# A change to a kernel

A Trainium2 kernel in Tile. Each change is traced through the code before it is run; then its result is given, and at the end why.

## The inputs

From the reference program:

~~~python
D_MODEL = 1024
BATCH = 1
SEQ = 512
DEPTH = 2
DEC_BATCH = 8
DEC_SEQ = 1
PAST_LEN = 4096
PAGE_SIZE = 128
N_MIXERS = 2
N_CHUNK_LAYERS = (DEPTH + N_MIXERS - 1) // N_MIXERS
N_DELTA_LAYERS = DEPTH // N_MIXERS
CHUNK = 128
D_A = 2 * D_MODEL
H_A = 8
HD_A = D_A // H_A
H_B = 8
DK = 128
DV = 128
KEY_DIM = H_B * DK
VAL_DIM = H_B * DV
QKV_DIM = 2 * KEY_DIM + VAL_DIM
B_IN_DIM = QKV_DIM + VAL_DIM + 2 * H_B
CONV_W = 4
DELTA_CHUNK = 64
D_FF = ((8 * D_MODEL + 3 * 256 - 1) // (3 * 256)) * 256
EPS = 1e-6
kernel_name = "hybrid_chunkmlp_gdn_decode_step"
_drawn_inputs = setup_inputs
def setup_inputs(seed: int = 0) -> dict:
    key = jax.random.key(seed)
    ks = jax.random.split(key, 24)
    f32 = jnp.float32
    NA, NB = N_CHUNK_LAYERS, N_DELTA_LAYERS
    def nrm(k, shape, scale):
        return jax.random.normal(k, shape, f32) * scale
    def gain(k, shape):
        return 1.0 + 0.05 * jax.random.normal(k, shape, f32)
    dt = jnp.exp(jax.random.uniform(ks[16], (NB, H_B), f32, math.log(1e-3), math.log(1e-1)))
    return {
        'x_prompt': nrm(ks[0], (BATCH, SEQ, D_MODEL), 1.0),
        'x_sample': nrm(ks[1], (DEC_BATCH, DEC_SEQ, D_MODEL), 1.0),
        'state_delta': nrm(ks[2], (NB, DEC_BATCH, H_B, DK, DV), 0.1),
        'state_conv': nrm(ks[3], (NB, DEC_BATCH, CONV_W - 1, QKV_DIM), 1.0),
        'norm_mix': gain(ks[4], (DEPTH, D_MODEL)),
        'norm_ffn': gain(ks[5], (DEPTH, D_MODEL)),
        'norm_final': gain(ks[6], (D_MODEL,)),
        'a_w_in': nrm(ks[7], (NA, D_MODEL, 2 * D_A), D_MODEL ** -0.5),
        'a_v_norm': gain(ks[8], (NA, D_A)),
        'a_w_spatial': nrm(ks[9], (NA, H_A, CHUNK, CHUNK), 0.5 * CHUNK ** -0.5),
        'a_b_spatial': 1.0 + 0.1 * jax.random.normal(ks[10], (NA, H_A, CHUNK), f32),
        'a_w_out': nrm(ks[11], (NA, D_A, D_MODEL), 0.5 * D_A ** -0.5),
        'b_w_in': nrm(ks[12], (NB, D_MODEL, B_IN_DIM), D_MODEL ** -0.5),
        'b_w_conv': nrm(ks[13], (NB, CONV_W, QKV_DIM), CONV_W ** -0.5),
        'b_a_log': jnp.log(jax.random.uniform(ks[14], (NB, H_B), f32, 1.0, 16.0)),
        'b_dt_bias': dt + jnp.log(-jnp.expm1(-dt)),
        'b_o_norm': gain(ks[15], (NB, DV)),
        'b_w_out': nrm(ks[17], (NB, VAL_DIM, D_MODEL), 0.5 * VAL_DIM ** -0.5),
        'ffn_w_in': nrm(ks[18], (DEPTH, D_MODEL, 2 * D_FF), D_MODEL ** -0.5),
        'ffn_w_out': nrm(ks[19], (DEPTH, D_FF, D_MODEL), 0.5 * D_FF ** -0.5),
    }
def setup_inputs(seed=0):
    import zlib
    import numpy as np
    out = dict(_drawn_inputs(seed))
    spreads = {}
    factors = {'b_o_norm': 3.707}
    for name, (base, spread) in spreads.items():
        noise = np.random.default_rng([zlib.crc32(name.encode()), seed]).standard_normal(out[name].shape)
        drawn = base * np.exp(spread * noise) if base else spread * noise
        out[name] = __import__('jax').numpy.asarray(drawn.astype(out[name].dtype))
    for name, factor in factors.items():
        out[name] = (out[name] * factor).astype(out[name].dtype)
    return out
~~~

## The kernel

This version passes the check below.

~~~python
from contextlib import ExitStack
import concourse.bass as bass
import concourse.tile as tile
from concourse import mybir
from concourse.masks import make_identity
from concourse._compat import with_exitstack
F32 = mybir.dt.float32
F32R = mybir.dt.float32r
I32 = mybir.dt.int32
AF = mybir.ActivationFunctionType
ALU = mybir.AluOpType
PSUM = bass.MemoryType.PSUM
P = 128
D = 1024
KD = D // P
DA = 2048
DFF = 2816
NF = DFF // P
H = 8
C = 128
NCH = 4
T = 512
NS = 8
TT = T + NS
QKV = 3072
GATE0 = 3072
BA0 = 4096
EPS = 1e-6
EARLY = 2
BIG = 1e30
HALF = ((0, 256), (256, 264))
PARTS = (((0, P), (P, P)), ((0, P), (P, P), (2 * P, NS)))
@with_exitstack
def trunk(
    ctx, tc,
    x_in, st_delta, st_conv, g_mix, g_ffn, g_fin,
    a_w_in, a_gv, a_wsT, a_b, a_w00, a_b00, a_w_out,
    b_w_in, b_w_ba, b_wc, b_alog, b_dtb, b_go, b_w_out,
    f_w_in, f_w_out,
    y_a, y_b, nd_prompt, nd_sample, cv_new, cv_old, chunk_v,
):
    nc = tc.nc
    cst = ctx.enter_context(tc.tile_pool(name="cst", bufs=1))
    big = ctx.enter_context(tc.tile_pool(name="big", bufs=1))
    wraw = ctx.enter_context(tc.tile_pool(name="wraw", bufs=3))
    wspl = ctx.enter_context(tc.tile_pool(name="wspl", bufs=3))
    t1p = ctx.enter_context(tc.tile_pool(name="t1p", bufs=6))
    t2p = ctx.enter_context(tc.tile_pool(name="t2p", bufs=6))
    sm = ctx.enter_context(tc.tile_pool(name="sm", bufs=2))
    sc = ctx.enter_context(tc.tile_pool(name="sc", bufs=3))
    mmp = ctx.enter_context(tc.tile_pool(name="mmp", bufs=3, space=PSUM))
    axp = ctx.enter_context(tc.tile_pool(name="axp", bufs=3, space=PSUM))
    sxp = ctx.enter_context(tc.tile_pool(name="sxp", bufs=2, space=PSUM))
    uid = [0]
    def nm(s):
        uid[0] += 1
        return f"{s}{uid[0]}"
    def region(i, shape, name, dt=F32):
        return big.tile(shape, dt, tag=f"R{i}", name=nm(name))
    def t1(shape=(P, 264)):
        return t1p.tile(list(shape), F32, tag="t1", name=nm("t1_"))
    def t2(shape=(P, 528)):
        return t2p.tile(list(shape), F32, tag="t2", name=nm("t2_"))
    def small(shape, name):
        return sm.tile(list(shape), F32, tag=name, name=nm(name))
    def mmps():
        return mmp.tile([P, 512], F32, tag="mm", name=nm("mm"))
    def axps():
        return axp.tile([P, 512], F32, tag="ax", name=nm("ax"))
    def sxps():
        return sxp.tile([P, 512], F32, tag="sx", name=nm("sx"))
    def sc2():
        return sc.tile([P, 4, P], F32, tag="sc2", name=nm("sc2_"))
    V, S, G, PE = nc.vector, nc.scalar, nc.gpsimd, nc.tensor
    ones = cst.tile([P, P], F32, name="ones")
    G.memset(ones, 1.0)
    warm = cst.tile([P, 1], F32, name="warm")
    S.activation(warm, ones[:, 0:1], AF.Gelu_apprx_tanh)
    ident = cst.tile([P, P], F32, name="ident")
    make_identity(nc, ident)
    def const_load(ap, shape, name):
        t = cst.tile(list(shape), F32, name=name)
        nc.sync.dma_start(t, ap)
        return t
    def rsqrt(s, n, p=P):
        if n <= 32:
            y = sm.tile([P, 32], F32, tag="rs_y", name=nm("rs_y"), bufs=4)[:p, :n]
            u = sm.tile([P, 32], F32, tag="rs_u", name=nm("rs_u"))[:p, :n]
        else:
            y, u = t1()[:p, :n], t1()[:p, :n]
        yi = y.bitcast(I32)
        V.tensor_scalar(yi, s.bitcast(I32), 1, None, ALU.logical_shift_right)
        V.tensor_scalar(yi, yi, -1, 0x5F1FFFF9, ALU.mult, ALU.add)
        V.scalar_tensor_tensor(u, y, -0.375 * 0.703952253, y, ALU.mult, ALU.mult)
        V.tensor_tensor(u, u, s, ALU.mult)
        V.scalar_tensor_tensor(y, u, 0.375 * 0.703952253 * 2.38924456, y, ALU.add, ALU.mult)
        V.scalar_tensor_tensor(u, y, 64.0 / 9.0, y, ALU.mult, ALU.mult)
        V.tensor_tensor(u, u, s, ALU.mult)
        V.scalar_tensor_tensor(u, u, -10.0 / 3.0, u, ALU.add, ALU.mult)
        V.scalar_tensor_tensor(y, u, 5.0, y, ALU.add, ALU.mult)
        return y
    def load_raw(src, nk, parts=1):
        raw = wraw.tile([P, 8, P], F32, tag="raw", name=nm("raw"))
        n = nk // parts
        for i in range(0, nk, n):
            nc.sync.dma_start(raw[:, i:i + n, :], src[:, i:i + n, :])
        return raw
    def split_w(raw, nk, eng=None, parts=1):
        w = wspl.tile([P, 2, 8, P], F32R, tag="wsp", name=nm("wsp"))
        n = nk // parts
        for i in range(0, nk, n):
            r, hi = raw[:, i:i + n, :], w[:, 0, i:i + n, :]
            S.copy(hi, r)
            (eng or V).tensor_tensor(w[:, 1, i:i + n, :], r, hi.bitcast(F32), ALU.subtract)
        return w
    def weights(src, nk=KD, eng=None):
        return split_w(load_raw(src, nk), nk, eng)
    steps = {}
    done = [0]
    def after(n, step):
        steps.setdefault(done[0] + n, []).append(step)
    def mm3(w, nk, act, h):
        ps = products(w, nk, act, h)
        done[0] += 1
        for step in steps.pop(done[0], ()):
            step()
        return ps
    def pin(ins):
        tc.keep_in_program_order(ins)
    def products(w, nk, act, h):
        c0, n = HALF[h]
        ps = mmps()
        i, last = 0, 3 * nk - 1
        for k in range(nk):
            for a, b in ((0, 0), (0, 1), (1, 0)):
                PE.matmul(ps[:, :n], lhsT=w[:, a, k, :], rhs=act[b][:, k, c0:c0 + n], start=(i == 0), stop=(i == last))
                i += 1
        return ps
    def split_act(tmp, act, k, c0, n, eng=None):
        hi = act[0][:, k, c0:c0 + n]
        S.copy(hi, tmp)
        (eng or G).tensor_tensor(act[1][:, k, c0:c0 + n], tmp, hi.bitcast(F32), ALU.subtract)
    class Norm:
        def __init__(self):
            self.acc = sm.tile([P, TT], F32, tag="sqacc", name=nm("sqacc"), bufs=1)
            self.r = None
            self.rest = {}
        def add(self, x, k, h, eng=None, split=False):
            c0, n = HALF[h]
            a = self.acc[:, c0:c0 + n]
            if k == 0:
                S.activation(a, x[:, k, c0:c0 + n], AF.Square)
            else:
                t = t1()[:, :n]
                S.activation(t, x[:, k, c0:c0 + n], AF.Square)
                if split and k == KD - 1:
                    self.rest[h] = t
                    return
                (eng or G).tensor_tensor(a, a, t, ALU.add)
        def factors(self, h):
            c0, n = HALF[h]
            ps = axps()
            s = small([P, 3], "nrm_s")
            G.memset(s, 1.0)
            for i, (o, w) in enumerate(PARTS[h]):
                rest = self.rest.get(h)
                pin(PE.matmul(ps[:w, i:i + 1], lhsT=self.acc[:, c0 + o:c0 + o + w], rhs=ones[:, 0:1], start=True, stop=rest is None))
                if rest is not None:
                    pin(PE.matmul(ps[:w, i:i + 1], lhsT=rest[:, o:o + w], rhs=ones[:, 0:1], start=False, stop=True))
            V.tensor_scalar(s[:, 0:2], ps[:, 0:2], 1.0 / D, EPS, ALU.mult, ALU.add)
            if h:
                V.tensor_scalar(s[:NS, 2:3], ps[:NS, 2:3], 1.0 / D, EPS, ALU.mult, ALU.add)
            return rsqrt(s, 3)
        def finish(self, h, at=1):
            c0, n = HALF[h]
            dg = []
            def reduce():
                r = self.factors(h)
                for i, (o, w) in enumerate(PARTS[h]):
                    dg.append(t1()[:w, :w])
                    V.tensor_scalar(dg[i], ident[:w, :w], r[:w, i:i + 1], None, ALU.mult)
            def spread():
                rb = axps()
                for i, (o, w) in enumerate(PARTS[h]):
                    pin(
                        PE.matmul(rb[:, o:o + w], lhsT=ones[:w, :], rhs=dg[i], start=True, stop=True))
                if self.r is None:
                    self.r = sm.tile([P, TT], F32, tag="rbc", name=nm("rbc"), bufs=1)
                S.copy(self.r[:, c0:c0 + n], rb[:, :n])
            after(at, reduce)
            after(at + 1, spread)
        def scaled(self, ps, h):
            c0, n = HALF[h]
            t = t1()[:, :n]
            V.tensor_tensor(t, ps[:, :n], self.r[:, c0:c0 + n], ALU.mult)
            return t
    class Feed:
        def __init__(self, x, gain, regions, name, after=None):
            self.x, self.gain, self.regions, self.name, self.after = x, gain, regions, name, after
            self.act = self.norm = None
        def __call__(self, k, h, eng=None):
            self.split(k, h)
            self.square(k, h, eng)
        def split(self, k, h):
            if self.act is None:
                self.act = act_pair(*self.regions, self.name)
                self.norm = Norm()
            c0, n = HALF[h]
            xs = self.x[:, k, c0:c0 + n]
            hi = self.act[0][:, k, c0:c0 + n]
            gk = self.gain[:, k:k + 1]
            S.activation(hi, xs, AF.Copy, scale=gk)
            V.scalar_tensor_tensor(self.act[1][:, k, c0:c0 + n], xs, gk, hi.bitcast(F32), ALU.mult, ALU.subtract)
            if self.after:
                self.after(k, h)
        def square(self, k, h, eng=None, at=1):
            self.norm.add(self.x, k, h, V if k >= 6 else eng)
            if k == KD - 1:
                self.norm.finish(h, at)
    def act_pair(i, j, name):
        return (region(i, [P, 8, TT], name + "h", F32R), region(j, [P, 8, TT], name + "l", F32R))
    def out_proj(w_out, k0, nk, act, x, xin=None, then=None, early=((), ()), halves=(0, 1), tail=2):
        ws, first = dict(early[0]), dict(early[1])
        order = [(j, h) for h in range(2) for j in ws] + [(n, h) for n in range(len(ws), 8 - tail) for h in range(2)]
        for j, h in order + [(j, h) for h in halves for j in range(8 - tail, 8)]:
            if j not in ws:
                ws[j] = weights(w_out[j][:, k0:k0 + nk, :], nk, G if then and j >= 6 else V)
            c0, w = HALF[h]
            ps = mm3(ws[j], nk, act, h) if h or j not in first else first[j]
            dst = x[:, j, c0:c0 + w]
            V.tensor_tensor(dst, ps[:, :w], (xin(j)[:, c0:c0 + w] if xin else dst), ALU.add)
            if then:
                then(j, h)
    ps = mmps()
    for i in range(14):
        PE.matmul(ps[:, :P], lhsT=ones, rhs=ones, start=True, stop=True)
    x = region(0, [P, KD, TT], "x")
    gmix = const_load(g_mix, (P, 2, KD), "gmix")
    raw0 = []
    for h in range(2):
        c0, n = HALF[h]
        for q in range(0, KD, 2):
            nc.sync.dma_start(x[:, q:q + 2, c0:c0 + n], x_in[:, q:q + 2, c0:c0 + n])
            if (h, q) in ((0, 0), (0, 6)):
                raw0.append(load_raw(a_w_in[16 + len(raw0)], KD, 2 if q == 0 else 1))
    gv = const_load(a_gv, (P, 16), "gv")
    w00 = const_load(a_w00.partition_broadcast(P), (P, 16), "w00")
    b00 = const_load(a_b00.partition_broadcast(P), (P, 16), "b00")
    gffn = const_load(g_ffn, (P, 2, KD), "gffn")
    gfin = const_load(g_fin, (P, KD), "gfin")
    feed = Feed(x, gmix[:, 0], (1, 2), "hn")
    w0 = []
    for h in range(2):
        for k in range(KD):
            if k in (1, 7) and not h:
                w0.append(split_w(raw0[len(w0)], KD, V, 2 if k == 1 else 1))
            feed.split(k, h)
    hn, norm = feed.act, feed.norm
    misc = region(7, [P, 4160], "misc")
    wsT = misc[:, 0:1024].rearrange("p (g t) -> p g t", g=8)
    bb = misc[:, 1024:2048].rearrange("p (g t) -> p g t", g=8)
    wsm = misc[:, 2048:3072].rearrange("p (g t) -> p g t", g=8)
    nc.sync.dma_start(wsm, a_wsT)
    nc.sync.dma_start(bb, a_b.partition_broadcast(P))
    G.affine_select(wsT, wsm, [[0, 8], [1, C]], ALU.is_ge, 0.0, base=0, channel_multiplier=-1)
    vtm = [region(5, [P, 2, DA], "vtmA"), region(6, [P, 2, DA], "vtmB")]
    vs = misc[:, 3072:3200].rearrange("p (n b) -> p n b", n=16)
    ssv = small([P, 8, NCH], "ssv")
    def transposed(u, vf):
        for j in range(2):
            G.tensor_copy(vs[:, 2 * u + j, :], vf[j][:, T:TT])
        for c in range(NCH):
            ps = axps()
            for j in range(2):
                PE.transpose(ps[:, j * P:(j + 1) * P], vf[j][:, c * C:(c + 1) * C], ident)
            dst = vtm[c // 2][:, c % 2, u * 256:(u + 1) * 256]
            V.tensor_copy(dst, ps[:, :256])
            S.activation(t1()[:, :256], ps[:, :256], AF.Square, accum_out=ssv[:, u, c:c + 1])
    for u in range(8):
        ws = [weights(a_w_in[16 + 2 * u + j], eng=G if u == 1 else V) if u else w0[j] for j in range(2)]
        vf = [t2(), t2()]
        order = ((0, 0), (1, 0), (0, 1), (1, 1))
        for j, h in order:
            c0, nn = HALF[h]
            ps = mm3(ws[j], KD, hn, h)
            if u > 1:
                S.activation(vf[j][:, c0:c0 + nn], norm.scaled(ps, h), AF.Gelu_apprx_tanh)
            else:
                V.tensor_copy(vf[j][:, c0:c0 + nn], ps[:, :nn])
        if not u:
            for h in range(2):
                for k in range(KD):
                    feed.square(k, h, V, 1 + 2 * h)
            vf0 = vf
            continue
        if u == 1:
            for v in (vf0, vf):
                for j, h in order:
                    c0, nn = HALF[h]
                    f = v[j][:, c0:c0 + nn]
                    V.tensor_tensor(f, f, norm.r[:, c0:c0 + nn], ALU.mult)
                    S.activation(f, f, AF.Gelu_apprx_tanh)
            transposed(0, vf0)
        transposed(u, vf)
    sv = small([P, NCH], "sv")
    V.tensor_reduce(sv, ssv.rearrange("p u c -> p c u"), mybir.AxisListType.X, ALU.add)
    V.tensor_scalar(sv, sv, 1.0 / DA, EPS, ALU.mult, ALU.add)
    rv = rsqrt(sv, NCH)
    for c in range(NCH):
        v_c = vtm[c // 2][:, c % 2, :]
        if c % 2:
            S.activation(v_c, v_c, AF.Copy, scale=rv[:, c:c + 1])
        else:
            V.tensor_scalar(v_c, v_c, rv[:, c:c + 1], None, ALU.mult)
    sq16 = t1()[:, :128].rearrange("p (n b) -> p n b", n=16)
    G.tensor_tensor(sq16, vs, vs, ALU.mult)
    svs = small([P, NS], "svs")
    V.tensor_reduce(svs, sq16.rearrange("p n b -> p b n"), mybir.AxisListType.X, ALU.add)
    ps = axps()
    PE.matmul(ps[:, :NS], lhsT=ones, rhs=svs, start=True, stop=True)
    V.tensor_scalar(svs, ps[:, :NS], 1.0 / DA, EPS, ALU.mult, ALU.add)
    rvs = rsqrt(svs, NS)
    G.tensor_tensor(vs, vs, rvs[:, None, :].to_broadcast((P, 16, NS)), ALU.mult)
    G.tensor_tensor(vs, vs, gv[:, :, None].to_broadcast((P, 16, NS)), ALU.mult)
    nc.sync.dma_start(chunk_v, vs)
    mixs = misc[:, 3200:3328].rearrange("p (n b) -> p n b", n=16)
    G.tensor_tensor(mixs, vs, w00[:, :, None].to_broadcast((P, 16, NS)), ALU.mult)
    G.tensor_tensor(mixs, mixs, b00[:, :, None].to_broadcast((P, 16, NS)), ALU.add)
    feed = Feed(x, gffn[:, 0], (1, 2), "hf")
    for half in range(2):
        mid = act_pair(3, 4, "mid")
        ws = {}
        for k, h in [(k, h) for k in range(6) for h in range(2)] + [(6, 0), (7, 0), (6, 1), (7, 1)]:
            if True:
                if k not in ws:
                    ws[k] = weights(a_w_in[half * 8 + k])
                n = half * 8 + k
                c0, nn = HALF[h]
                ps = mm3(ws[k], KD, hn, h)
                ug = norm.scaled(ps, h)
                S.activation(ug, ug, AF.Gelu_apprx_tanh)
                px = axps()
                for i in range(2):
                    PE.matmul(px[:, i * C:(i + 1) * C], lhsT=vtm[h][:, i, n * P:(n + 1) * P], rhs=wsT[:, n // 2, :], start=True, stop=True)
                m = t1()
                V.scalar_tensor_tensor(
                    m[:, :256].rearrange("p (c t) -> p c t", c=2), px[:, :256].rearrange("p (c t) -> p c t", c=2),
                    gv[:, n:n + 1], bb[:, n // 2, None, :].to_broadcast((P, 2, C)), ALU.mult, ALU.add)
                if h:
                    G.tensor_copy(m[:, 256:264], mixs[:, n, :])
                V.tensor_tensor(m[:, :nn], m[:, :nn], ug, ALU.mult)
                split_act(m[:, :nn], mid, k, c0, nn)
        out_proj(a_w_out, half * 8, 8, mid, x, then=feed if half else None)
    def ffn(layer, x, feed, then):
        w_in, w_out = f_w_in[layer], f_w_out[layer]
        hf, norm = feed.act, feed.norm
        for c0f, nk in ((0, 8), (8, 8), (16, 6)):
            mid = act_pair(3, 4, "fm")
            for k in range(nk):
                wg = weights(w_in[c0f + k], eng=G if c0f + k == 0 else V)
                sg = []
                for h in range(2):
                    c0, nn = HALF[h]
                    s = norm.scaled(mm3(wg, KD, hf, h), h)
                    S.activation(s, s, AF.Silu)
                    G.tensor_tensor(s, s, norm.r[:, c0:c0 + nn], ALU.mult)
                    sg.append(s)
                wu = weights(w_in[NF + c0f + k], eng=G if c0f + k == 0 else V)
                for h in range(2):
                    c0, nn = HALF[h]
                    ps = mm3(wu, KD, hf, h)
                    V.tensor_tensor(sg[h], ps[:, :nn], sg[h], ALU.mult)
                    split_act(sg[h], mid, k, c0, nn)
            out_proj(w_out, c0f, nk, mid, x, then=then if c0f == 16 else None, halves=(layer, 1 - layer), tail=2 + layer)
    x_d = tc.dram_tile([P, KD, TT], F32, name="x_d")
    def spill(k, h):
        if h:
            nc.sync.dma_start(x_d[:, k, :], x[:, k, :])
    feed_b = Feed(x, gmix[:, 1], (1, 2), "hb", after=spill)
    wba = region(5, [P, 2, 8, P], "wba", F32R)
    rba = region(6, [P, 8, 16], "rba")
    G.memset(wba.bitcast(F32), 0.0)
    nc.sync.dma_start(rba, b_w_ba)
    S.copy(wba[:, 0, :, 0:16], rba)
    V.tensor_tensor(wba[:, 1, :, 0:16], rba, wba[:, 0, :, 0:16].bitcast(F32), ALU.subtract)
    ffn(0, x, feed, feed_b)
    hb, norm = feed_b.act, feed_b.norm
    gate_d = tc.dram_tile([P, H, TT], F32, name="gate_d")
    rows_d = tc.dram_tile([96, C], F32, name="rows_d")
    smp_d = tc.dram_tile([NS, 3, H], F32, name="smp_d")
    dl_d = tc.dram_tile([H, NS, P], F32, name="dl_d")
    wc = const_load(b_wc, (P, 24, 4), "wc")
    go = const_load(b_go, (P, 1), "go")
    late = region(7, [P, 592], "late")
    stc = late[:, :576].rearrange("p (j n b) -> p j n b", j=3, n=24)
    nc.sync.dma_start(stc, st_conv)
    alog, dtb = late[:, 576:584], late[:, 584:592]
    nc.sync.dma_start(alog, b_alog.partition_broadcast(P))
    nc.sync.dma_start(dtb, b_dtb.partition_broadcast(P))
    nc.sync.dma_start(cv_old, stc[:, 1:3])
    cs = cst.tile([P, 24, NS], F32, name="cs")
    for j in range(3):
        wj = wc[:, :, j:j + 1].to_broadcast((P, 24, NS))
        if j == 0:
            G.tensor_tensor(cs, stc[:, j], wj, ALU.mult)
        else:
            t = t1()[:, :192].rearrange("p (n b) -> p n b", n=24)
            G.tensor_tensor(t, stc[:, j], wj, ALU.mult)
            G.tensor_tensor(cs, cs, t, ALU.add)
    order = [8 + i for i in range(8)] + [24 + i for i in range(5)] + [0, 1, 2, 3, 16, 17, 18, 19, 4, 5, 6, 7, 20, 21, 22, 23, 29, 30, 31]
    ready = {}
    POOL_LO = 17
    def stream(n):
        i = order.index(n)
        for j in order[i:i + 2]:
            if j not in ready:
                ready[j] = weights(b_w_in[j], eng=G if i < POOL_LO else V)
        return ready[n]
    bas = t2()
    for h in range(2):
        c0, nn = HALF[h]
        ps = mm3(wba, KD, hb, h)
        V.tensor_tensor(bas[:16, c0:c0 + nn], ps[:16, :nn], norm.r[:16, c0:c0 + nn], ALU.mult)
    cum = t1()[:, :C]
    G.affine_select(cum, ones, [[1, C]], ALU.is_ge, 0.0, base=0, channel_multiplier=-1)
    ba = small([P, 16, 5], "ba")
    G.memset(ba, 0.0)
    ps = axps()
    for c in range(NCH):
        PE.transpose(ps[:, c * 16:(c + 1) * 16], bas[:16, c * C:(c + 1) * C], ident[:16, :16])
    V.tensor_copy(ba[:, :, 0:4], ps[:, 0:64].rearrange("p (c e) -> p e c", c=4))
    ps = axps()
    PE.transpose(ps[:NS, 0:16], bas[:16, T:TT], ident[:16, :16])
    V.tensor_copy(ba[:NS, :, 4], ps[:NS, 0:16])
    ax = small([P, H, 5], "ax")
    V.tensor_tensor(ax, ba[:, 8:16, :], dtb[:, :, None].to_broadcast((P, H, 5)), ALU.add)
    sp = small([P, H, 5], "sp")
    V.scalar_tensor_tensor(sp, ax, -1.0, ax, ALU.mult, ALU.max)
    beta = cst.tile([P, H, 5], F32, name="beta")
    ea = small([P, H], "ea")
    S.activation(ea, alog, AF.Exp)
    S.activation(sp, sp, AF.Exp, scale=-1.0)
    S.activation(beta, ba[:, 0:8, :], AF.Exp, scale=-1.0)
    S.activation(sp, sp, AF.Ln, bias=1.0)
    V.tensor_scalar(beta, beta, 1.0, None, ALU.add)
    V.reciprocal(beta, beta)
    V.scalar_tensor_tensor(sp, ax, 0.0, sp, ALU.max, ALU.add)
    g = cst.tile([P, H, 5], F32, name="g")
    V.scalar_tensor_tensor(g, sp, -1.0, ea[:, :, None].to_broadcast((P, H, 5)), ALU.mult, ALU.mult)
    ps = axps()
    PE.matmul(ps[:, 0:32], lhsT=cum, rhs=g[:, :, 0:4], start=True, stop=True)
    PE.matmul(ps[:, 32:64], lhsT=ones, rhs=g[:, :, 0:4], start=True, stop=True)
    rows = cst.tile([P, 3, 32], F32, name="rows")
    gc = rows[:, 0]
    V.tensor_copy(gc, ps[:, 0:32])
    egl = cst.tile([P, H, NCH], F32, name="egl")
    S.activation(egl.rearrange("p h c -> p (h c)"), ps[:, 32:64], AF.Exp)
    kdec = cst.tile([P, 32], F32, name="kdec")
    V.tensor_tensor(kdec, ps[:, 32:64], gc, ALU.subtract)
    S.activation(kdec, kdec, AF.Exp)
    S.activation(rows[:, 1], gc, AF.Exp)
    V.scalar_tensor_tensor(rows[:, 2].rearrange("p (h c) -> p h c", c=4), rows[:, 1].rearrange("p (h c) -> p h c", c=4), -1.0, beta[:, :, 0:4], ALU.mult, ALU.mult)
    ps = axps()
    PE.transpose(ps[:96, :C], rows.rearrange("p a b -> p (a b)"), ident)
    rsb = t1()
    S.copy(rsb[:96, :C], ps[:96, :C])
    nc.sync.dma_start(rows_d, rsb[:96, :C])
    rows_v = rows_d.rearrange("(a h c) t -> a h c t", a=3, c=NCH)
    smp = small([NS, 3, H], "smp")
    S.activation(smp[:, 0], g[:NS, :, 4], AF.Exp)
    V.tensor_copy(smp[:, 1], beta[:NS, :, 4])
    V.tensor_tensor(smp[:, 2], smp[:, 0], smp[:, 1], ALU.mult)
    nc.sync.dma_start(smp_d, smp)
    smb = cst.tile([P, NS, 3, H], F32, name="smb")
    nc.sync.dma_start(smb, smp_d.partition_broadcast(P))
    egb = smb[:, :, 0]
    def decay(t, hd, keep, sign, base):
        t4 = t[:, 4 * hd:4 * hd + 4]
        nc.sync.dma_start(t4, rows_v[0, hd].partition_broadcast(P))
        G.affine_select(t4, t4, [[0, 4], [-sign, C]], keep, sign * BIG, base=0, channel_multiplier=sign)
        V.tensor_tensor(t4, t4, gc[:, 4 * hd:4 * hd + 4, None].to_broadcast((P, 4, C)), ALU.subtract)
    L = region(7, [P, 32, P], "L")
    def row_bcast(kind, hd):
        t = t2((P, NCH, C))
        nc.sync.dma_start(t, rows_v[kind, hd].partition_broadcast(P))
        return t
    def conv_tile(w, n, dst, y=None):
        raw = t2()
        V.memset(raw[:, 0:3], 0.0)
        for h in range(2):
            c0, nn = HALF[h]
            ps = mm3(w, KD, hb, h)
            V.tensor_tensor(raw[:, 3 + c0:3 + c0 + nn], ps[:, :nn], norm.r[:, c0:c0 + nn], ALU.mult)
        nc.sync.dma_start(cv_new[:, n, :], raw[:, 512:523])
        y = y if y is not None else t2()[:, :TT]
        S.activation(y[:, :T], raw[:, 0:T], AF.Copy, scale=wc[:, n, 0:1])
        for j in range(1, 4):
            V.scalar_tensor_tensor(y[:, :T], raw[:, j:j + T], wc[:, n, j:j + 1], y[:, :T], ALU.mult, ALU.add)
        V.scalar_tensor_tensor(y[:, T:TT], raw[:, 515:523], wc[:, n, 3:4], cs[:, n, :], ALU.mult, ALU.add)
        S.activation(dst if dst is not None else y, y, AF.Silu)
        return y
    r5, r6 = region(5, [P, 4160], "r5"), region(6, [P, 4160], "r6")
    knT = r5[:, 0:4096].rearrange("p (h t) -> p h t", h=H)
    vsf = r5[:, 4096:4160].rearrange("p (h b) -> p h b", h=H)
    kt = r6[:, 0:4096].rearrange("p (q d) -> p q d", q=32)
    gts = r6[:, 4096:4160].rearrange("p (h b) -> p h b", h=H)
    def gate_tile(hd):
        w = stream(24 + hd)
        gt = t2()
        for h in range(2):
            c0, nn = HALF[h]
            S.activation(gt[:, c0:c0 + nn], norm.scaled(mm3(w, KD, hb, h), h), AF.Silu)
        G.tensor_copy(gts[:, hd, :], gt[:, T:TT])
        nc.sync.dma_start(gate_d[:, hd, :], gt[:, :TT])
    def lanes(ps):
        return ps.rearrange("p (c t) -> p c t", c=4)
    kqs = cst.tile([P, 2, H, NS], F32, name="kqs")
    kcs = region(3, [P, H, TT], "kcs")
    kns = region(0, [P, H, NCH, C], "kns")
    def key_tile(hd):
        q0 = hd * 4
        kc = conv_tile(stream(8 + hd), 8 + hd, None, kcs[:, hd, :])
        G.tensor_copy(kqs[:, 0, hd, :], kc[:, T:TT])
        kn = kns[:, hd]
        def normalise():
            pk = axps()
            ssk = small([P, NCH], "ssk")
            for c in range(NCH):
                pin(PE.transpose(pk[:, c * C:(c + 1) * C], kc[:, c * C:(c + 1) * C], ident))
            jk = t1()
            for c in range(NCH):
                S.activation(jk[:, :C], pk[:, c * C:(c + 1) * C], AF.Square, accum_out=ssk[:, c:c + 1])
            V.tensor_scalar(ssk, ssk, EPS, None, ALU.add)
            rk = rsqrt(ssk, 4)
            V.tensor_tensor(kn, lanes(pk), rk[:, :, None].to_broadcast((P, NCH, C)), ALU.mult)
        def back():
            ps = axps()
            for c in range(NCH):
                pin(PE.transpose(ps[:, c * C:(c + 1) * C], kn[:, c], ident))
            S.copy(knT[:, hd, :], ps)
            G.tensor_tensor(kt[:, q0:q0 + 4], kn, kdec[:, q0:q0 + 4, None].to_broadcast((P, NCH, C)), ALU.mult)
            if hd >= 6:
                lower(hd)
        after(2, normalise)
        after(4 if hd < 7 else 3, back)
    def lower(hd):
        q0 = hd * 4
        ps = axps()
        for c in range(NCH):
            kk = knT[:, hd, c * C:(c + 1) * C]
            PE.matmul(ps[:, c * C:(c + 1) * C], lhsT=kk, rhs=kk, start=True, stop=True)
        for c in range(NCH):
            V.scalar_tensor_tensor(L[:, q0 + c, :], ps[:, c * C:(c + 1) * C], beta[:, hd, c:c + 1], L[:, q0 + c, :], ALU.mult, ALU.mult)
    for hd in range(H):
        key_tile(hd)
        if hd < 4:
            decay(L, 2 * hd, ALU.is_gt, 1, 0)
            decay(L, 2 * hd + 1, ALU.is_gt, 1, 0)
        if hd in (2, 4):
            half = L[:, 8 * hd - 16:8 * hd]
            S.activation(half, half, AF.Exp, scale=-1.0)
        if hd >= 5:
            lower(2 * (hd - 5))
            lower(2 * (hd - 5) + 1)
    gate_tile(0)
    gate_tile(1)
    inv = region(0, [P, 4160], "inv")
    W = inv[:, 0:1024].rearrange("p (a b) -> p a b", a=32)
    X = inv[:, 1024:2048].rearrange("p (a b) -> p a b", a=32)
    Xc = inv[:, 2048:3072].rearrange("p (a b) -> p a b", a=32)
    Zc = inv[:, 3072:4096].rearrange("p (a b) -> p a b", a=32)
    Lv = L.rearrange("p q j -> p j q")
    for b in range(4):
        o = 32 * b
        V.transpose(W[o:o + 32], Lv[o:o + 32, o:o + 32, :])
    G.memset(X, 0.0)
    G.memset(inv[:, 1024:2048:33], 1.0)
    tmp = sc2().rearrange("p a b -> p (a b)")
    for j in range(31):
        n, m = 31 - j, j + 1
        tm = tmp[:, 256 * (j % 2):256 * (j % 2) + n * m].rearrange("p (a b) -> p a b", a=n)
        V.tensor_tensor(tm, W[:, j, j + 1:32, None].to_broadcast((P, n, m)), X[:, j, None, 0:m].to_broadcast((P, n, m)), ALU.mult)
        V.tensor_tensor(X[:, j + 1:32, 0:m], X[:, j + 1:32, 0:m], tm, ALU.subtract)
    V.transpose(Xc, X.rearrange("p i c -> p c i"))
    V.transpose(Zc, X)
    Xb = region(3, [P, 32, P], "Xb")
    Zb = region(4, [P, 32, P], "Zb")
    for hd in range(H):
        G.memset(Zb[:, 4 * hd:4 * hd + 4], 0.0)
        G.memset(Xb[:, 4 * hd:4 * hd + 4], 0.0)
    for b in range(4):
        o = 32 * b
        S.copy(Xb[o:o + 32, :, o:o + 32], Xc[o:o + 32].rearrange("p c q -> p q c"))
        V.tensor_copy(Zb[o:o + 32, :, o:o + 32], Zc[o:o + 32].rearrange("p c q -> p q c"))
    for hd in range(2, 5):
        gate_tile(hd)
    q_f = region(0, [P, H, TT], "q")
    def query_conv(hd):
        qc = q_f[:, hd, :]
        conv_tile(stream(hd), hd, qc)
        G.tensor_copy(kqs[:, 1, hd, :], qc[:, T:TT])
    def merge(hd):
        bank = axps if hd % 2 else sxps
        Lq, Xq, Zq = (t[:, hd * 4:hd * 4 + 4] for t in (L, Xb, Zb))
        qab = sc2().rearrange("p a b -> p (a b)")
        qa = qab[:, :256].rearrange("p (a q j) -> p a q j", a=2, q=4)
        G.memset(qa, 0.0)
        pq = bank()[:, 0:128].rearrange("p (q j) -> p q j", q=4)
        for a in range(2):
            o, e = 64 * a, 64 * a + 32
            for c in range(NCH):
                PE.matmul(pq[o:e, c], lhsT=Lq[:, c, o:e], rhs=Zq[:, c, e:e + 32], start=True, stop=True)
            V.tensor_copy(qa[o:e, a], pq[o:e])
        ps = bank()
        pz = ps[:, 0:128].rearrange("p (q j) -> p q j", q=4)
        px = ps[:, 128:256].rearrange("p (q j) -> p q j", q=4)
        for a in range(2):
            o, e = 64 * a, 64 * a + 32
            for c in range(NCH):
                PE.matmul(pz[o:e, c], lhsT=Xq[:, c, o:e], rhs=qa[:, a, c], start=True, stop=True)
                PE.matmul(px[o:e, c], lhsT=qa[:, a, c], rhs=Xq[:, c, o:e], start=True, stop=True)
        for a in range(2):
            o, e = 64 * a, 64 * a + 32
            zz = Zq[o:e, :, e:e + 32]
            V.tensor_tensor(zz, zz, pz[o:e], ALU.subtract)
            xx = Xq[e:e + 32, :, o:e]
            V.tensor_tensor(xx, xx, px[o:e], ALU.subtract)
        ps = bank()
        pv = ps[:64, 0:256].rearrange("p (q j) -> p q j", q=4)
        zr = Zq[:, :, 64:128]
        for c in range(NCH):
            PE.matmul(pv[:, c], lhsT=Lq[:, c, 0:64], rhs=zr[:, c], start=True, stop=True)
        qb = qab[:, 256:].rearrange("p (q j) -> p q j", q=4)
        G.memset(qb[64:128], 0.0)
        S.copy(qb[0:64], pv)
        ps = bank()
        pv = ps[:64, 0:256].rearrange("p (q j) -> p q j", q=4)
        for c in range(NCH):
            PE.matmul(pv[:, c], lhsT=Xq[:, c, 0:64], rhs=qb[:, c], start=True, stop=True)
        V.tensor_tensor(zr[0:64], zr[0:64], pv, ALU.subtract)
    AT = L
    for hd in range(H):
        merge(hd)
        decay(AT, hd, ALU.is_ge, -1, 0)
        if hd % 2:
            query_conv(hd // 2)
    bv = region(3, [P, NCH, H, P], "bv")
    for gr in range(2):
        half = AT[:, 16 * gr:16 * gr + 16]
        S.activation(half, half, AF.Exp)
    def query_post(hd):
        qc = q_f[:, hd, :]
        ps = axps()
        for c in range(NCH):
            PE.transpose(ps[:, c * C:(c + 1) * C], qc[:, c * C:(c + 1) * C], ident)
        for c in range(NCH):
            cc = slice(c * C, (c + 1) * C)
            S.activation(ps[:, cc], ps[:, cc], AF.Square, accum_out=ssq[:, hd, c:c + 1])
        ps = axps()
        for c in range(NCH):
            cc = slice(c * C, (c + 1) * C)
            PE.matmul(ps[:, cc], lhsT=knT[:, hd, cc], rhs=qc[:, cc], start=True, stop=True)
        a4 = AT[:, hd * 4:hd * 4 + 4, :]
        V.tensor_tensor(a4, lanes(ps), a4, ALU.mult)
        er = row_bcast(1, hd).rearrange("p c t -> p (c t)")
        G.tensor_tensor(qc[:, :T], qc[:, :T], er, ALU.mult)
    def value_tile(hd):
        vc = conv_tile(stream(16 + hd), 16 + hd, None)
        G.tensor_copy(vsf[:, hd, :], vc[:, T:TT])
        ps = axps()
        for c in range(NCH):
            PE.transpose(ps[:, c * C:(c + 1) * C], vc[:, c * C:(c + 1) * C], ident)
        V.tensor_tensor(bv[:, :, hd, :], lanes(ps), beta[:, hd, 0:4, None].to_broadcast((P, NCH, P)), ALU.mult)
    ssq = cst.tile([P, H, NCH], F32, name="ssq")
    rqs = cst.tile([P, H, NCH], F32, name="rqs")
    rq2 = cst.tile([P, H, NCH], F32, name="rq2")
    Sd = cst.tile([P, H, P], F32, name="Sd")
    def q_scale(gr):
        hs = slice(4 * gr, 4 * gr + 4)
        s16 = ssq[:, hs].rearrange("p h c -> p (h c)")
        r16 = rqs[:, hs].rearrange("p h c -> p (h c)")
        V.tensor_scalar(s16, s16, EPS, None, ALU.add)
        V.tensor_scalar(r16, rsqrt(s16, 16), float(P) ** -0.5, None, ALU.mult)
        V.tensor_tensor(rq2[:, hs], rqs[:, hs], rqs[:, hs], ALU.mult)
    def scan_step(gr, c):
        cc = slice(c * C, (c + 1) * C)
        hs = slice(4 * gr, 4 * gr + 4)
        heads = list(enumerate(range(4 * gr, 4 * gr + 4)))
        o_c = bv[:, c, hs, :]
        rhs, S4 = o_c, Sd[:, hs, :]
        po = None
        if c:
            ps = sxps()
            for i, hd in heads:
                PE.matmul(ps[:, i * P:(i + 1) * P], lhsT=knT[:, hd, cc], rhs=Sd[:, hd, :], start=True, stop=True)
            rhs = sc2()
            for i, hd in heads:
                V.scalar_tensor_tensor(rhs[:, i], ps[:, i * P:(i + 1) * P], rows[:, 2, hd * 4 + c:hd * 4 + c + 1], o_c[:, i], ALU.mult, ALU.add)
            po = sxps()
            for i, hd in heads:
                PE.matmul(po[:, i * P:(i + 1) * P], lhsT=q_f[:, hd, cc], rhs=Sd[:, hd, :], start=(i == 0), stop=False, skip_group_check=True)
            G.tensor_tensor(S4, S4, egl[:, hs, c:c + 1].to_broadcast((P, 4, P)), ALU.mult)
        ps = sxps()
        for i, hd in heads:
            PE.matmul(ps[:, i * P:(i + 1) * P], lhsT=Zb[:, hd * 4 + c, :], rhs=rhs[:, i, :], start=True, stop=True)
        vn = sc2()
        S.copy(vn, lanes(ps))
        ps = sxps()
        for i, hd in heads:
            PE.matmul(ps[:, i * P:(i + 1) * P], lhsT=kt[:, hd * 4 + c, :], rhs=vn[:, i, :], start=True, stop=True)
        if c:
            V.tensor_tensor(S4, S4, lanes(ps), ALU.add)
        else:
            V.tensor_copy(S4, lanes(ps))
        po = po or sxps()
        for i, hd in heads:
            PE.matmul(po[:, i * P:(i + 1) * P], lhsT=AT[:, hd * 4 + c, :], rhs=vn[:, i, :], start=not c, stop=True, skip_group_check=True)
        S.copy(o_c, lanes(po))
        so = small([P, 4], "so")
        jk = sc2()
        for i in range(4):
            S.activation(jk[:, i], o_c[:, i, :], AF.Square, accum_out=so[:, i:i + 1])
        V.tensor_tensor(so, so, rq2[:, hs, c], ALU.mult)
        V.tensor_scalar(so, so, 1.0 / P, EPS, ALU.mult, ALU.add)
        ro = rsqrt(so, 4)
        V.tensor_tensor(ro, ro, rqs[:, hs, c], ALU.mult)
        (V if gr and c == 3 else G).tensor_tensor(o_c, o_c, ro[:, :, None].to_broadcast((P, 4, P)), ALU.mult)
    def sample_norm(gr):
        hs = slice(4 * gr, 4 * gr + 4)
        kq = kqs[:, :, hs, :]
        sq = t1()[:, :64]
        V.tensor_tensor(sq.rearrange("p (a h b) -> p a h b", a=2, h=4), kq, kq, ALU.mult)
        ps = axps()
        PE.matmul(ps[:, :64], lhsT=ones, rhs=sq, start=True, stop=True)
        skq = small([P, 64], "skq")
        V.tensor_scalar(skq, ps[:, :64], EPS, None, ALU.add)
        r = rsqrt(skq, 64).rearrange("p (a h b) -> p a h b", a=2, h=4)
        V.tensor_tensor(kqs[:, 0, hs], kqs[:, 0, hs], r[:, 0], ALU.mult)
        V.scalar_tensor_tensor(kqs[:, 1, hs], kqs[:, 1, hs], float(P) ** -0.5, r[:, 1], ALU.mult, ALU.mult)
    pkq = cst.tile([P, H, NS, 2], F32, name="pkq")
    states = []
    def sample_load():
        hd, i = divmod(len(states), 2)
        st = t2()[:, :512].rearrange("p (b v) -> p b v", b=4)
        nc.sync.dma_start(st, st_delta[4 * i:4 * i + 4, hd].rearrange("b k v -> k b v"))
        states.append(st)
    def sample_step():
        hd, i = divmod(len(states) - 1, 2)
        ps = axps()
        for b in range(4):
            pin(PE.matmul(ps[:, 2 * b:2 * b + 2], lhsT=states[-1][:, b, :], rhs=kqs[:, :, hd, 4 * i + b], start=True, stop=True))
        V.tensor_copy(pkq[:, hd, 4 * i:4 * i + 4], ps[:, :8].rearrange("p (b a) -> p b a", a=2))
        if len(states) < 2 * H:
            sample_load()
    def sample_finish(gr):
        hs = slice(4 * gr, 4 * gr + 4)
        ef, bf, ebf = (smb[:, :, a, hs].rearrange("p b h -> p h b") for a in range(3))
        pk, pq = pkq[:, hs, :, 0], pkq[:, hs, :, 1]
        def cell():
            return t1()[:, :32].rearrange("p (h b) -> p h b", h=4)
        def total(t):
            ps = axps()
            PE.matmul(ps[:, :32], lhsT=ones, rhs=t.rearrange("p h b -> p (h b)"), start=True, stop=True)
            return ps[:, :32].rearrange("p (h b) -> p h b", h=4)
        kq, dl = cell(), cell()
        V.tensor_tensor(kq, kqs[:, 0, hs], kqs[:, 1, hs], ALU.mult)
        V.tensor_tensor(dl, vsf[:, hs], bf, ALU.mult)
        kqt = total(kq)
        V.tensor_tensor(pk, pk, ebf, ALU.mult)
        V.tensor_tensor(dl, dl, pk, ALU.subtract)
        V.tensor_tensor(pq, pq, ef, ALU.mult)
        V.tensor_tensor(pk, dl, kqt, ALU.mult)
        V.tensor_tensor(pk, pk, pq, ALU.add)
        ps = axps()
        PE.transpose(ps[:32, :P], dl.rearrange("p h b -> p (h b)"), ident)
        dlt = t1()
        S.copy(dlt[:32, :P], ps[:32, :P])
        nc.sync.dma_start(dl_d[hs].rearrange("h b v -> (h b) v"), dlt[:32, :P])
        V.tensor_tensor(kq, pk, pk, ALU.mult)
        so = small([P, 32], "sso")
        V.tensor_scalar(so.rearrange("p (h b) -> p h b", h=4), total(kq), 1.0 / P, EPS, ALU.mult, ALU.add)
        ro = rsqrt(so, 32).rearrange("p (h b) -> p h b", h=4)
        V.scalar_tensor_tensor(pk, pk, go, ro, ALU.mult, ALU.mult)
    for hd in range(4):
        query_post(hd)
        value_tile(hd)
    q_scale(0)
    sample_norm(0)
    sample_load()
    for n in range(8):
        after(n + 1, sample_step)
    for c in range(NCH):
        scan_step(0, c)
        query_conv(4 + c)
        query_post(4 + c)
    sample_finish(0)
    sample_norm(1)
    for n in range(8):
        after(n + 5, sample_step)
    for hd in range(4, 8):
        value_tile(hd)
    q_scale(1)
    def o_post(h):
        c0 = HALF[h][0]
        for p in range(4):
            pair = slice(2 * p, 2 * p + 2)
            gt = t2()[:, :512].rearrange("p (h t) -> p h t", h=2)
            nc.sync.dma_start(gt, gate_d[:, pair, c0:c0 + 256])
            pt = axps()
            for j in range(2):
                for i in range(2):
                    o = (2 * j + i) * C
                    PE.transpose(pt[:, o:o + C], bv[:, 2 * h + i, 2 * p + j, :], ident)
            V.scalar_tensor_tensor(gt, pt.rearrange("p (h t) -> p h t", h=2), go, gt, ALU.mult, ALU.mult)
            hi = ob[0][:, pair, c0:c0 + 256]
            S.copy(hi, gt)
            V.tensor_tensor(ob[1][:, pair, c0:c0 + 256], gt, hi.bitcast(F32), ALU.subtract)
    scan_step(1, 0)
    gate_tile(5)
    scan_step(1, 1)
    gate_tile(6)
    gate_tile(7)
    sample_finish(1)
    V.tensor_tensor(gts, gts, pkq[:, :, :, 0], ALU.mult)
    ob = act_pair(1, 2, "ob")
    o_post(0)
    wo = [(j, weights(b_w_out[j])) for j in range(EARLY)]
    scan_step(1, 2)
    first = [(j, mm3(w, KD, ob, 0)) for j, w in wo]
    scan_step(1, 3)
    nc.sync.dma_start(nd_prompt, Sd)
    o_post(1)
    hi = ob[0][:, :, T:TT]
    S.copy(hi, gts)
    V.tensor_tensor(ob[1][:, :, T:TT], gts, hi.bitcast(F32), ALU.subtract)
    x = region(0, [P, KD, TT], "x2")
    xt = {}
    def xin(n):
        if n not in xt:
            xt[n] = t2()
            nc.sync.dma_start(xt[n][:, :TT], x_d[:, n, :])
        return xt[n]
    feed = Feed(x, gffn[:, 1], (5, 6), "hf")
    out_proj(b_w_out, 0, 8, ob, x, xin=xin, then=feed, early=(wo, first))
    fin, xg = Norm(), []
    def last(k, h):
        if not xg:
            xg.append(region(7, [P, KD, TT], "xg"))
        c0, n = HALF[h]
        fin.add(x, k, h, G if h else V, split=True)
        S.activation(xg[0][:, k, c0:c0 + n], x[:, k, c0:c0 + n], AF.Copy, scale=gfin[:, k:k + 1])
        if k < KD - 1:
            return
        if h:
            def store():
                r = fin.r[:, None, c0:c0 + n]
                for k0, k1, eng in ((0, 2, V), (2, 5, G), (5, 8, G)):
                    y = xg[0][:, k0:k1, c0:c0 + n]
                    eng.tensor_tensor(y, y, r.to_broadcast((P, k1 - k0, n)), ALU.mult)
                    nc.sync.dma_start(y_b[:, k0:k1, :], y)
            fin.finish(h)
            after(2, store)
        else:
            pts = []
            for half in range(2):
                for i in range(2):
                    pt = (mmps, sxps)[half]()
                    for k2 in range(4):
                        pin(PE.transpose(pt[:, k2 * P:(k2 + 1) * P], xg[0][:, 4 * half + k2, i * P:(i + 1) * P], ident))
                    pts.append((half, i, pt))
                if not half:
                    r = fin.factors(h)
            for half, i, pt in pts:
                yt = t2()[:, :512]
                if i:
                    S.activation(yt, pt, AF.Copy, scale=r[:, i:i + 1])
                else:
                    V.tensor_scalar(yt, pt, r[:, i:i + 1], None, ALU.mult)
                (nc.scalar if i else nc.sync).dma_start(y_a[i * P:(i + 1) * P, 512 * half:512 * half + 512], yt)
    def new_states(hd, i, n):
        bs = slice(4 * i, 4 * i + 4)
        t = []
        def load():
            st, db = sc2(), sc2()
            nc.sync.dma_start(st, st_delta[bs, hd].rearrange("b k v -> k b v"))
            nc.sync.dma_start(db, dl_d[hd, bs].partition_broadcast(P))
            t.extend((st, db))
        def update():
            st, db = t
            pin(G.tensor_tensor(st, st, egb[:, bs, hd:hd + 1].to_broadcast((P, 4, P)), ALU.mult))
            for b in range(4):
                V.scalar_tensor_tensor(st[:, b], db[:, b], kqs[:, 0, hd, 4 * i + b:4 * i + b + 1], st[:, b], ALU.mult, ALU.add)
            nc.sync.dma_start(nd_sample[bs, hd].rearrange("b k v -> k b v"), st)
        after(n, load)
        after(n + 3, update)
    for hd in range(H):
        for i in range(2):
            new_states(hd, i, 10 + 7 * (2 * hd + i))
    ffn(1, x, feed, last)
def kernel(**inputs):
    import numpy as np
    import concourse.bacc as _bacc
    import concourse.tile as _tile
    from concourse.bass_utils import run_bass_kernel_spmd as _run
    def cc(a):
        return np.ascontiguousarray(a)
    i = {k: np.asarray(v) for k, v in inputs.items()}
    xa = np.concatenate([i["x_prompt"].reshape(T, D), i["x_sample"].reshape(NS, D)], axis=0)
    def wt(w):
        k, n = w.shape
        return cc(w.reshape(k // P, P, n // P, P).transpose(2, 1, 0, 3))
    arrays = {
        "x": cc(xa.reshape(TT, KD, P).transpose(2, 1, 0)),
        "st_delta": cc(i["state_delta"][0]),
        "st_conv": cc(i["state_conv"][0].reshape(NS, 3, 24, P).transpose(3, 1, 2, 0)),
        "g_mix": cc(i["norm_mix"].reshape(2, KD, P).transpose(2, 0, 1)),
        "g_ffn": cc(i["norm_ffn"].reshape(2, KD, P).transpose(2, 0, 1)),
        "g_fin": cc(i["norm_final"].reshape(KD, P).T),
        "a_w_in": wt(i["a_w_in"][0]),
        "a_gv": cc(i["a_v_norm"][0].reshape(16, P).T),
        "a_wsT": cc(i["a_w_spatial"][0].transpose(2, 0, 1)),
        "a_b": cc(i["a_b_spatial"][0]),
        "a_w00": cc(np.repeat(i["a_w_spatial"][0, :, 0, 0], 2)),
        "a_b00": cc(np.repeat(i["a_b_spatial"][0, :, 0], 2)),
        "a_w_out": wt(i["a_w_out"][0]),
        "b_w_in": wt(i["b_w_in"][0][:, :BA0]),
        "b_w_ba": cc(i["b_w_in"][0][:, BA0:].reshape(KD, P, 16).transpose(1, 0, 2)),
        "b_wc": cc(i["b_w_conv"][0].reshape(4, 24, P).transpose(2, 1, 0)),
        "b_alog": cc(i["b_a_log"][0]),
        "b_dtb": cc(i["b_dt_bias"][0]),
        "b_go": cc(i["b_o_norm"].reshape(P, 1)),
        "b_w_out": wt(i["b_w_out"][0]),
        "f_w_in": np.stack([wt(w) for w in i["ffn_w_in"]]),
        "f_w_out": np.stack([wt(w) for w in i["ffn_w_out"]]),
    }
    outs = {
        "ya": (HALF[0][1], D),
        "yb": (P, KD, HALF[1][1]),
        "nd_prompt": (P, H, P),
        "nd_sample": (NS, H, P, P),
        "cv_new": (P, 24, 3 + NS),
        "cv_old": (P, 2, 24, NS),
        "chunk_v": (P, 16, NS),
    }
    nc = _bacc.Bacc("TRN2", target_bir_lowering=False, num_devices=1)
    args = [nc.dram_tensor(f"in_{k}", a.shape, mybir.dt.from_np(a.dtype), kind="ExternalInput").ap() for k, a in arrays.items()]
    args += [nc.dram_tensor(f"out_{k}", s, F32, kind="ExternalOutput").ap() for k, s in outs.items()]
    with _tile.TileContext(nc) as tc:
        trunk(tc, *args)
    r = _run(nc, [{f"in_{k}": a for k, a in arrays.items()}], core_ids=[0])
    o = {k: np.asarray(r.results[0][f"out_{k}"]) for k in outs}
    y = np.concatenate([o["ya"], o["yb"].transpose(2, 1, 0).reshape(-1, D)], axis=0)
    cn = o["cv_new"].transpose(2, 1, 0).reshape(3 + NS, QKV)
    co = o["cv_old"].transpose(3, 1, 2, 0).reshape(NS, 2, QKV)
    conv_s = np.concatenate([co, cn[3:].reshape(NS, 1, QKV)], axis=1)
    return (
        cc(y[:T]).reshape(1, T, D),
        cc(y[T:]).reshape(NS, 1, D),
        cc(o["nd_prompt"].transpose(1, 0, 2)).reshape(1, 1, H, P, P),
        cc(cn[:3]).reshape(1, 1, 3, QKV),
        o["nd_sample"].reshape(1, NS, H, P, P),
        cc(conv_s).reshape(1, NS, 3, QKV),
        cc(o["chunk_v"].transpose(2, 1, 0)).reshape(1, NS, 1, DA),
    )
~~~

## The check

Each version is built for the chip and then run in the instruction-level simulator with its race detector on. The run must end, and the outputs must be finite and agree with the reference within bounds. A version can fail by a data race, a semaphore race, a deadlock, NaN or inf, wrong values, a read of memory that it has not written, or a refusal by the build. The simulator fills memory that was never written with NaN and refuses most reads of bytes that still belong to an earlier tile. Tile gives a tile its slot at its first write; tiles of one tag take their slots in the order in which the code first writes them, while other ready work may be reordered; a deadlock over slots is found when the kernel is built.

## Change 1, to the kernel above

~~~diff
--- before.py
+++ after.py
@@ -539,8 +539,7 @@
                 pin(PE.transpose(ps[:, c * C:(c + 1) * C], kn[:, c], ident))
             S.copy(knT[:, hd, :], ps)
             G.tensor_tensor(kt[:, q0:q0 + 4], kn, kdec[:, q0:q0 + 4, None].to_broadcast((P, NCH, C)), ALU.mult)
-            if hd >= 6:
-                lower(hd)
+            lower(hd)
         after(2, normalise)
         after(4 if hd < 7 else 3, back)
     def lower(hd):
@@ -559,9 +558,6 @@
         if hd in (2, 4):
             half = L[:, 8 * hd - 16:8 * hd]
             S.activation(half, half, AF.Exp, scale=-1.0)
-        if hd >= 5:
-            lower(2 * (hd - 5))
-            lower(2 * (hd - 5) + 1)
     gate_tile(0)
     gate_tile(1)
     inv = region(0, [P, 4160], "inv")
~~~

### Trace

1. The diff, in order.
   - Hunk 1: in `back()`, inside `key_tile`, the guard `if hd >= 6` goes, so `lower(hd)` runs for every head. It touches `knT[:, hd]`, one `ax` PSUM tile, `beta[:, hd]` and `L[:, 4*hd:4*hd+4]`.
   - Hunk 2: the `if hd >= 5` block with `lower(0)` to `lower(5)` goes from the head loop. It touches the same buffers. No shape, tag or pool is altered.

2. Coverage. Before, heads 0 to 5 came from the loop (hd=5: 0,1; hd=6: 2,3; hd=7: 4,5) and heads 6,7 from `back`. Now all eight come from `back`, each once. No head is lost or doubled.

3. When does `back(hd)` run? `after(n, step)` files the step under `done[0] + n`, and `mm3` runs it at once when `done[0]` reaches that count. `key_tile` makes two `mm3` calls in `conv_tile`, then registers its steps. Let d be the count after the conv of `key_tile(0)`. `key_tile(1)` reaches d+1 and d+2, and `key_tile(2)` reaches d+3 and d+4. `back(0)` is filed under d+4, so it is emitted inside `conv_tile` of `key_tile(2)`, at its h=1 product.

4. Operands of `lower(0)`. `S.copy(knT[:, hd, :], ps)` stands just before it in the same `back`, so the keys are written. `beta` is finished before the loop. `L[:, 0:4]` was written by `decay(L, 0, ...)` in iteration 0. Its matmuls write 4 x 128 fp32 columns, one 2 KiB bank, as for heads 6 and 7 before. Nothing unwritten is read.

5. Slots. Inside `back`, the first `ax` tile is read by `S.copy`, and `lower` then takes a second. The pool has three, and neither tile needs the other kept after that copy. The nested use already has this shape for heads 6 and 7, and its readers depend on nothing later. No slot cycle follows.

6. What state is `L[:, 0:4]` in at d+4? The exponential is `if hd in (2, 4): half = L[:, 8 * hd - 16:8 * hd]`, then `S.activation(half, half, AF.Exp, scale=-1.0)`. For hd=2 this is `L[:, 0:16]`, heads 0 to 3, and it stands after `key_tile(2)` returns. Step 3 puts `lower(0)` inside `key_tile(2)`. So head 0 is multiplied first and exponentiated second. Tile keeps the traced read and write dependencies on `L`, so it preserves this order and raises no race.

7. The other heads: `back(1)` falls in `key_tile(3)`, after the exp of iteration 2. `back(2)` falls in `key_tile(4)` and `back(3)` in `key_tile(5)`, both fine. `back(4)` falls in `key_tile(6)`, after the exp of `L[:, 16:32]` in iteration 4, and `back(5)` in `key_tile(7)`. Head 6 falls in `gate_tile(0)`, and head 7, with offset 3, in the first product of `gate_tile(1)`. The consumer `V.transpose(W..., Lv...)` comes after all of them. Only head 0 is misplaced.

8. Numbers for head 0. `decay(L, 0, ALU.is_gt, 1, 0)` keeps p > t and fills the diagonal and the upper triangle with `sign * BIG` = 1e30; subtracting `gc` leaves 1e30. `lower(0)` makes this kk * beta * 1e30. The diagonal has kk about 1, so exp of a huge negative number gives 0. Off the diagonal kk is the dot product of two normalised silu keys of 128 dimensions, and some of the thousands of pairs are negative. For kk = -0.05 and beta = 0.5 the entry is -2.5e28, and exp with `scale=-1.0` sees +2.5e28. Does the fp32 result stay finite? It overflows near 88, so it is +inf.

9. Does the inf reach the results? `merge(0)` multiplies `lhsT=Lq[:, c, o:e]` by `Zq[:, c, e:e + 32]` over all 128 partitions. At a=1, columns 64 to 95 on partitions 0 to 63 are upper-triangle entries, some inf, while `Zb` there is 0 from `G.memset(Zb...)`. Inf times 0 is NaN in `pq`. It goes on into `qa`, `Zb`, the scan of head 0, `Sd` and `nd_prompt`. The strictly lower entries of head 0 would be wrong as well, but the NaN covers them.

10. Forecast. The build, slots and dependencies look sound. The fault is certain on every schedule, being set by program order: the Exp over head 0 of `L` overflows to inf, and NaN follows in `merge(0)`. Finite wrong values rank behind it.

Verdict before the run: it produces NaN or inf (chance of passing: 2 in 100).

### Result

The version produced NaN or inf.

~~~text
NonfiniteError: dt.float32@L851_8102_set:[[4096, 128], [1, 2048]]_acted has 1281 nonfinite elements, 0.4886627197265625%
~~~

## Trying a fix

Steps 6 and 8 found it. The message's row of 4096 is all of `L`, and its 2048 is `L[:, 0:16]`; `_acted` marks the Exp's output. The 1281 nonfinite elements are 0.4887% of 128 x 2048. The Exp must precede `lower(0)`; its inputs are ready after iteration 1.

~~~diff
--- before.py
+++ after.py
@@ -556,6 +556,6 @@
             decay(L, 2 * hd, ALU.is_gt, 1, 0)
             decay(L, 2 * hd + 1, ALU.is_gt, 1, 0)
-        if hd in (2, 4):
-            half = L[:, 8 * hd - 16:8 * hd]
+        if hd in (1, 3):
+            half = L[:, 8 * hd - 8:8 * hd + 8]
             S.activation(half, half, AF.Exp, scale=-1.0)
     gate_tile(0)
~~~

Iteration 1 ends with the decays of heads 0 to 3 written, and iteration 3 with those of 4 to 7, so the slices 0:16 and 16:32 are complete. `back(0)` comes in `key_tile(2)` and `back(4)` in `key_tile(6)`, both after their Exp. No tile is added. The remaining risk is slot order: an `ax` tile per `lower` inside `back`, a pattern heads 6 and 7 already used. A second hidden fault seems unlikely. Chance of passing: 94 in 100.

The patched version passed the check.

The run confirms that both `Exp` halves may stand one iteration earlier and that all eight `lower` calls may stay in `back`; the patched version was not run on a chip. The patch cures the fault and keeps the whole change. It gives up the room that `key_tile(2)` and `key_tile(4)` left between the last `decay` and its `Exp`. Moving the second half was not needed, since `back(4)` already followed it.

## Why change 1 failed

The rule comes from the code: two in-place operations on one tile that do not commute must be traced in the intended order, because Tile keeps whatever order is traced. Before the change the `if hd >= 5` block protected head 0, since its `lower(0)` stood after the `hd == 2` exponential. A chip would compute wrong values too (not run): the same order leaves even the kept entries of head 0 computed as the exponential of a product.

The trace in hindsight. Steps 3 and 6 decided it, and the recount agrees with them. The other heads fall at d+6, d+8, d+10, d+12, d+14, d+16 and d+17, each after its own exponential, as step 7 says; the patched version left those seven calls where they were and passed. The failing run bears out step 8, that some key products are negative and that their exponentials overflow: head 0 has 4 x 8128 = 32512 strictly upper places, and a small share of them became nonfinite. The run stopped at that exponential, so step 9's NaN in `merge(0)` was not reached and its path stays not run.

To carry over. When a call moves into a step deferred with `after`, count the `mm3` calls to find where it is emitted, and check this for every head against every in-place operation on the same tile that does not commute with it, here a multiply against `Exp` over a 1e30 mask.
